# A change to a kernel

A Trainium2 kernel in Tile. Each change is traced through the code before it is run; then its result is given, and at the end why.

## The inputs

From the reference program:

~~~python
D_MODEL = 1024
BATCH = 1
SEQ = 256
DEPTH = 1
HEAD_DIM = 64
N_HEADS_MOBA = 8
N_HEADS_SB = 8
D_MOBA = N_HEADS_MOBA * HEAD_DIM
D_SB = N_HEADS_SB * HEAD_DIM
MOBA_BLOCK = 256
MOBA_TOP_K = 3
Q_CHUNK = 128
ROPE_THETA = 500000.0
ROPE_DIM = HEAD_DIM // 4
D_FF = 2816
FFN_RES = 0.5
EPS = 1e-6
D_IN = 3 * D_MOBA + 3 * D_SB + 2 * D_MODEL
NEG = -1e30
kernel_name = "hybrid_moba_stickbreaking_macaron"
_drawn_inputs = setup_inputs
def setup_inputs(seed: int = 0) -> dict:
    key = jax.random.key(seed)
    ks = jax.random.split(key, 18)
    def w(k, shape, fan_in):
        return jax.random.normal(k, shape, jnp.float32) * fan_in ** -0.5
    def gain(k):
        return 1.0 + 0.05 * jax.random.normal(k, (DEPTH, D_MODEL), jnp.float32)
    return {
        "x": jax.random.normal(ks[0], (BATCH, SEQ, D_MODEL), jnp.float32),
        "positions": jnp.broadcast_to(jnp.arange(SEQ, dtype=jnp.int32), (BATCH, SEQ)),
        "ffn1_norm": gain(ks[1]),
        "ffn1_w_gate": w(ks[2], (DEPTH, D_MODEL, D_FF), D_MODEL),
        "ffn1_w_up": w(ks[3], (DEPTH, D_MODEL, D_FF), D_MODEL),
        "ffn1_w_down": w(ks[4], (DEPTH, D_FF, D_MODEL), D_FF),
        "mix_norm": gain(ks[5]),
        "w_in": w(ks[6], (DEPTH, D_MODEL, D_IN), D_MODEL),
        "b_gate": 0.02 * jax.random.normal(ks[7], (DEPTH, 2 * D_MODEL), jnp.float32),
        "w_branch_moba": w(ks[8], (DEPTH, D_MOBA, D_MODEL), D_MOBA),
        "w_branch_sb": w(ks[9], (DEPTH, D_SB, D_MODEL), D_SB),
        "w_out": w(ks[10], (DEPTH, D_MODEL, D_MODEL), D_MODEL),
        "ffn2_norm": gain(ks[11]),
        "ffn2_w_gate": w(ks[12], (DEPTH, D_MODEL, D_FF), D_MODEL),
        "ffn2_w_up": w(ks[13], (DEPTH, D_MODEL, D_FF), D_MODEL),
        "ffn2_w_down": w(ks[14], (DEPTH, D_FF, D_MODEL), D_FF),
        "final_norm": 1.0 + 0.05 * jax.random.normal(ks[15], (D_MODEL,), jnp.float32),
    }
def setup_inputs(seed=0):
    import zlib
    import numpy as np
    out = dict(_drawn_inputs(seed))
    spreads = {}
    factors = {'b_gate': 8.0, 'ffn2_norm': 3.029}
    for name, (base, spread) in spreads.items():
        noise = np.random.default_rng([zlib.crc32(name.encode()), seed]).standard_normal(out[name].shape)
        drawn = base * np.exp(spread * noise) if base else spread * noise
        out[name] = __import__('jax').numpy.asarray(drawn.astype(out[name].dtype))
    for name, factor in factors.items():
        out[name] = (out[name] * factor).astype(out[name].dtype)
    return out
~~~

## The kernel

This version passes the check below.

~~~python
from contextlib import ExitStack
import concourse.bass as bass
import concourse.tile as tile
from concourse import mybir
from concourse.masks import make_identity
from concourse._compat import with_exitstack
F32 = mybir.dt.float32
F32R = mybir.dt.float32r
BF16 = mybir.dt.bfloat16
I32 = mybir.dt.int32
AF = mybir.ActivationFunctionType
ALU = mybir.AluOpType
AX = mybir.AxisListType
PSUM = bass.MemoryType.PSUM
P = 128
T = 256
D = 1024
FF = 2816
KD = D // P
FB = FF // 256
KF = FF // P
HD = 64
NH = 8
EPS = 1e-6
NEG = -1e30
CH = 2
N_TILES = 376
W_IN = FB * KD + 2 * KF
W_BR = W_IN + 10 * KD
W_OUT = W_BR + 16
W_FFN2 = W_OUT + 2 * KD
TAIL = 4
WB = 10
D_HIDDEN, D_HIDDEN0, D_TURN, D_READY, D_NORM0, D_NORM, D_MERGE = 6, 13, 8, 7, 9, 4, 5
D_FIRST = (1, 8)
N_WARM = 11
D_LANE = 9
D_MOBA = (5, 5, 7)
D_STICK = (7, 6, 6, 6)
AHEAD = 7
INV_FREQ = [
    float.fromhex(s)
    for s in (
        "0x1.0p+0", "0x1.8d275ep-3", "0x1.34119p-5", "0x1.ddee9cp-8",
        "0x1.72ba44p-10", "0x1.1f91fp-12", "0x1.be2188p-15", "0x1.5a0f4ep-17",
    )
]
def _inv_two_pi_pieces(n):
    from fractions import Fraction
    rest = 1 / Fraction(
        "6.283185307179586476925286766559005768394338798750211641949889184615632812572417997256"
    )
    out = []
    for _ in range(n):
        e = 0
        while rest * Fraction(2) ** e < 2048:
            e += 1
        piece = Fraction(int(rest * Fraction(2) ** e)) / Fraction(2) ** e
        out.append(float(piece))
        rest -= piece
    return out
TURNS = _inv_two_pi_pieces(5)
TWO_PI = 6.2831850
class Weave:
    def __init__(self):
        self.now = 0
        self.tasks = []
    def add(self, gen, delay=0, long=False):
        self.tasks.append([self.now + delay, gen, long])
    def begin(self, gen):
        self.add(gen, next(gen))
    def _step(self, task):
        try:
            d = next(task[1])
        except StopIteration:
            self.tasks.remove(task)
            return True
        task[0] = self.now + max(d, 1)
        return d > 0
    def tick(self):
        self.now += 1
        for task in sorted(self.tasks, key=lambda task: task[2]):
            if task[0] <= self.now and self._step(task) and task[2]:
                return
    def flush(self, long=False):
        while any(long or not task[2] for task in self.tasks):
            self.now += 1
            for task in list(self.tasks):
                if long or not task[2]:
                    self._step(task)
class Weights:
    def __init__(self, nc, pool, early, stream, gain, bufs, ahead):
        self.early = early
        self.nc, self.pool, self.stream, self.gain = nc, pool, stream, gain
        self.bufs, self.ahead = bufs, ahead
        self.loaded = self.ready = self.freed = self.at = 0
        self.raw, self.parts = {}, {}
    def load(self, n, tiles=0):
        n = min(n, N_TILES // CH)
        while self.loaded < n * CH + tiles:
            c, j = divmod(self.loaded, CH)
            if j == 0:
                nm = f"raw{c}"
                self.raw[c] = self.early(nm) if c < 6 else self.pool.tile([P, CH * 512], F32, name=nm, tag="raw", bufs=3)
            step = 1 if c < 4 else CH
            s = slice(j * 512, (j + step) * 512)
            self.nc.sync.dma_start(self.raw[c][:, s], self.stream[c, :, s])
            self.loaded += step
    def split(self):
        i = self.ready
        self.load(i // CH + 1)
        raw = self.raw[i // CH][:, i % CH * 512:i % CH * 512 + 512]
        hi = self.pool.tile([P, 512], F32R, name=f"wh{i}", tag="wh", bufs=self.bufs)
        lo = self.pool.tile([P, 512], F32R, name=f"wl{i}", tag="wl", bufs=self.bufs)
        g = self.gain(i)
        if g is None:
            self.nc.scalar.copy(hi, raw)
            self.nc.vector.tensor_sub(lo, raw, hi.bitcast(F32))
        else:
            self.nc.scalar.activation(hi, raw, AF.Copy, scale=g)
            self.nc.vector.scalar_tensor_tensor(lo, raw, g, hi.bitcast(F32), op0=ALU.mult, op1=ALU.subtract)
        self.parts[i] = hi, lo
        self.ready += 1
        if i % CH == CH - 1:
            del self.raw[i // CH]
            self.load(i // CH + 1 + 3)
    def pump(self):
        if self.ready < min(self.freed + self.bufs, self.at + self.ahead, N_TILES):
            self.split()
    def get(self, i):
        self.at = max(self.at, i)
        while self.ready <= i:
            assert self.ready < self.freed + self.bufs
            self.split()
        return self.parts[i]
    def done(self, i):
        assert i == self.freed
        self.freed += 1
        del self.parts[i]
@with_exitstack
def hybrid_layer_kernel(ctx, tc, x, xt, pos, gains, g_final, bgate, wstream, out):
    nc = tc.nc
    ctx.enter_context(tc.manual_schedule(engines={mybir.EngineType.PE, mybir.EngineType.SP}))
    ordered = ExitStack()
    ordered.enter_context(tc.manual_schedule())
    consts = ctx.enter_context(tc.tile_pool(name="consts", bufs=1))
    wpool = ctx.enter_context(tc.tile_pool(name="wpool", bufs=1))
    work = ctx.enter_context(tc.tile_pool(name="work", bufs=1))
    psum = ctx.enter_context(tc.tile_pool(name="psum", bufs=1, space=PSUM))
    def acc_bank(nm):
        return psum.tile([P, 512], F32, name=nm, tag="acc", bufs=3)
    def y_bank(nm):
        return psum.tile([P, 512], F32, name=nm, tag="y", bufs=1)
    def two_banks(nm):
        return psum.tile([P, 1024], F32, name=nm, tag="pr", bufs=2)
    def big(nm, dt=F32R):
        return work.tile([P, 1024], dt, name=nm, tag="big", bufs=24)
    def wide(nm, w=768):
        return work.tile([P, w], F32, name=nm, tag="f", bufs=4)
    def wide_r(nm):
        return work.tile([P, 768], F32R, name=nm, tag="r", bufs=4)
    def row512(nm):
        return work.tile([P, 512], F32, name=nm, tag="tok", bufs=4)
    h = [consts.tile([P, D], F32, name=f"h{t}") for t in range(2)]
    gk = consts.tile([P, 3 * KD], F32, name="gk")
    posi = consts.tile([P, 2], I32, name="posi")
    def gain(i):
        for n, (lo, hi) in enumerate(((0, FB * KD), (W_IN, W_BR), (W_FFN2, W_FFN2 + FB * KD))):
            if lo <= i < hi:
                k = n * KD + (i - lo) % KD
                return gk[:, k:k + 1]
        return None
    W = Weights(nc, wpool, lambda nm: big(nm, F32), wstream, gain, WB, AHEAD)
    xin = [big(f"xin{j}", F32) for j in range(2)]
    def load_x(k0, k1):
        s = slice(k0 % 4 * T, k0 % 4 * T + (k1 - k0) * T)
        nc.sync.dma_start(xin[k0 // 4][:, s], xt[:, k0 * T:k1 * T])
    load_x(0, 1)
    nc.sync.dma_start(gk, gains)
    W.load(0, 1)
    load_x(1, 2)
    W.load(1)
    load_x(2, 4)
    W.load(2)
    load_x(4, 6)
    W.load(2, 1)
    load_x(6, 8)
    W.load(3)
    nc.sync.dma_start(h[0], x[0:P, :])
    W.load(5)
    nc.sync.dma_start(h[1], x[P:T, :])
    W.load(6)
    nc.sync.dma_start(posi, pos)
    nc.scalar.preload_act_table_set("silu_and_others")
    zeros = consts.tile([P, P], BF16, name="zeros")
    nc.vector.memset(zeros, 0.0)
    ident = consts.tile([P, P], F32, name="ident")
    make_identity(nc, ident)
    identb = consts.tile([P, P], BF16, name="identb")
    nc.gpsimd.tensor_copy(identb, ident)
    mask_a = consts.tile([P, 2, P], BF16, name="mask_a")
    nc.gpsimd.memset(mask_a, 0.0)
    mask_b = consts.tile([P, 2, P], BF16, name="mask_b")
    nc.gpsimd.memset(mask_b, 0.0)
    for j in range(2):
        nc.gpsimd.affine_select(out=mask_a[:, j, :], in_=mask_a[:, j, :], compare_op=ALU.is_ge, fill=NEG,
                                base=0, pattern=[[-1, P]], channel_multiplier=1)
        nc.gpsimd.affine_select(out=mask_b[:, j, :], in_=mask_b[:, j, :], compare_op=ALU.is_gt, fill=NEG,
                                base=0, pattern=[[1, P]], channel_multiplier=-1)
    ones_f = wide("ones_f", 256)
    nc.gpsimd.memset(ones_f, -1.0)
    nc.gpsimd.affine_select(out=ones_f[:, 0:P], in_=ones_f[:, 0:P], compare_op=ALU.is_ge, fill=0.0,
                            base=0, pattern=[[-1, P]], channel_multiplier=1)
    sums = consts.tile([P, 2 * P], F32R, name="sums")
    nc.gpsimd.tensor_copy(sums, ones_f)
    tri, ones = sums[:, 0:P], sums[:, P:2 * P]
    warm = y_bank("warm")
    def keep_warm(n):
        for _ in range(n):
            nc.tensor.matmul(warm.rearrange("p (a b) -> p a b", b=P), zeros, zeros.unsqueeze(1).to_broadcast([P, 4, P]),
                             start=True, stop=True)
    weave = Weave()
    marks = {}
    def mm3(o, ah, al, w, first, last):
        wh, wl = w
        nc.tensor.matmul(o, ah, wh, start=first, stop=False)
        nc.tensor.matmul(o, ah, wl, start=False, stop=False)
        nc.tensor.matmul(o, al, wh, start=False, stop=last)
    def unit(o, a, w, first, last):
        mm3(o, a[0], a[1], w, first, last)
        weave.tick()
        W.pump()
    def split(dst_h, dst_l, src, hi_engine=None, rest=nc.vector):
        (hi_engine or nc.scalar.copy)(dst_h, src)
        rest.tensor_sub(dst_l, src, dst_h.bitcast(F32))
    def square(t, ms, cols):
        junk = work.tile([P, D], BF16, name=f"sq_{ms.name}", tag="junk", bufs=1)
        nc.scalar.activation(junk[:, cols], h[t][:, cols], AF.Square, scale=1.0 / 32.0, accum_out=ms)
    def inv_rms(t, nm, r):
        v = consts.tile([P, 4], F32, name=f"v_{nm}{t}")
        m, half, e = v[:, 0:1], v[:, 1:2], v[:, 2:3]
        square(t, m, slice(0, D))
        yield 2
        nc.vector.tensor_scalar(m, m, EPS, None, op0=ALU.add)
        nc.vector.tensor_scalar(r.bitcast(I32), m.bitcast(I32), -0.5, 1597463007.0, op0=ALU.mult, op1=ALU.add)
        nc.gpsimd.tensor_scalar(half, m, -0.5, None, op0=ALU.mult)
        for _ in range(3):
            newton(nc.gpsimd, r, half, e)
    def newton(g, r, half, e):
        g.tensor_scalar(e, r, r, half, op0=ALU.mult, op1=ALU.mult)
        g.tensor_scalar(r, e, 1.5, r, op0=ALU.add, op1=ALU.mult)
    class Normed:
        def __init__(self, t, nm):
            self.t, self.nm = t, nm
            self.parts = big(f"{nm}h{t}"), big(f"{nm}l{t}")
            self.r = consts.tile([P, 1], F32, name=f"r_{nm}{t}")
        def half(self, c, src=None):
            s = slice(c * 512, c * 512 + 512)
            src = h[self.t][:, s] if src is None else src
            tp = two_banks(f"tp_{self.nm}{self.t}{c}")[:, 0:512]
            for k in range(4):
                nc.tensor.transpose(tp[:, k * P:(k + 1) * P], src[:, k * P:(k + 1) * P], ident)
            split(self.parts[0][:, s], self.parts[1][:, s], tp)
        def rms(self):
            weave.begin(inv_rms(self.t, self.nm, self.r))
        def blk(self, k):
            return [q[:, k * P:(k + 1) * P] for q in self.parts]
    class Given(Normed):
        made = [big(f"x{q}{j}") for j in range(2) for q in "hl"]
        def __init__(self, t):
            self.t, self.nm = t, "x"
            self.r = consts.tile([P, 1], F32, name=f"r_x{t}")
        @classmethod
        def split(cls, k0, k1):
            s = slice(k0 % 4 * T, k0 % 4 * T + (k1 - k0) * T)
            j = k0 // 4
            split(cls.made[2 * j][:, s], cls.made[2 * j + 1][:, s], xin[j][:, s])
        def blk(self, k):
            o = k % 4 * T + self.t * P
            return [q[:, o:o + P] for q in self.made[k // 4 * 2:k // 4 * 2 + 2]]
    def lagged(n, lag):
        for k in range(n + lag):
            if k < n:
                yield 0, k
            if k >= lag:
                yield 1, k - lag
    def ffn(base, xn, nm, on_half, lag, last=False):
        hts = []
        def hidden(b, t, bank, shs):
            sh = wide(f"sh_{nm}{b}_{t}", 512)
            silu = nc.scalar.activation(sh[:, 0:256], bank[:, 0:256], AF.Silu, scale=xn[t].r)
            prod = nc.vector.scalar_tensor_tensor(sh[:, 256:512], bank[:, 256:512], xn[t].r, sh[:, 0:256],
                                                  op0=ALU.mult, op1=ALU.mult)
            marks["silu"], marks["prod"] = silu.ins, prod.ins
            shs[t] = sh
        def later(f, *args):
            f(*args)
            return
            yield
        def transpose_hidden(b, shs):
            tp = two_banks(f"htp_{nm}{b}")
            for j in range(2):
                for t in range(2):
                    nc.tensor.transpose(tp[:, j * 256 + t * P:j * 256 + (t + 1) * P],
                                        shs[t][:, 256 + j * P:256 + (j + 1) * P], ident)
            s = slice(b % 2 * 512, b % 2 * 512 + 512)
            split(hts[b // 2][0][:, s], hts[b // 2][1][:, s], tp[:, 0:512])
            return
            yield
        for b in range(FB):
            if b % 2 == 0:
                hts.append((big(f"hth_{nm}{b}"), big(f"htl_{nm}{b}")))
            if b == 1:
                ordered.close()
            banks = {}
            shs = [None, None]
            for t, k in lagged(KD, 2 if b else lag):
                if k == 0:
                    banks[t] = acc_bank(f"gu_{nm}{b}_{t}")
                i = base + b * KD + k
                unit(banks[t], xn[t].blk(k), W.get(i), k == 0, k == KD - 1)
                if t == 1:
                    W.done(i)
                if k == KD - 1:
                    weave.add(later(hidden, b, t, banks[t], shs), 0 if b else D_FIRST[t])
            weave.add(transpose_hidden(b, shs), D_HIDDEN if b else D_HIDDEN0)
        base += FB * KD
        banks = {}
        def out_bank(t, c):
            if (t, c) not in banks:
                if (t, c) != (1, 1):
                    banks[t, c] = acc_bank(f"dn_{nm}{t}{c}")
                else:
                    banks[t, c] = y_bank(f"dn_{nm}{t}{c}")
                    if last:
                        banks[t, c] = banks[t, c], two_banks(f"dn_{nm}{t}{c}b")
            return banks[t, c]
        def down(t, c, k, i, piece=None):
            o = k % 4 * 256 + t * P
            ht = [q[:, o:o + P] for q in hts[k // 4]]
            w = W.get(i)
            bank = out_bank(t, c)
            if (t, c) == (1, 1) and last:
                for j in range(2) if piece is None else (piece,):
                    mm3(bank[j][:, 0:256], *ht, [q[:, j * 256:j * 256 + 256] for q in w], k == 0, k == KF - 1)
                weave.tick()
                W.pump()
            else:
                unit(bank, ht, w, k == 0, k == KF - 1)
        def residual(t, c, piece=None):
            if piece is None:
                ps, s = banks[t, c][:, 0:512], slice(c * 512, c * 512 + 512)
            else:
                ps = banks[t, c][piece][:, 0:256]
                s = slice(c * 512 + piece * 256, c * 512 + piece * 256 + 256)
            nc.vector.scalar_tensor_tensor(h[t][:, s], ps, 0.5, h[t][:, s], op0=ALU.mult, op1=ALU.add)
        head = KF - TAIL
        for k in range(head):
            for c in range(2):
                for t in range(2):
                    down(t, c, k, base + 2 * k + c)
                W.done(base + 2 * k + c)
        weave.flush()
        if last:
            ordered.enter_context(tc.manual_schedule())
        for t in range(2):
            for c in range(2):
                pieces = (0, 1) if last and (t, c) == (1, 1) else (None,)
                for piece in pieces:
                    for k in range(head, KF):
                        i = base + 2 * head + c * TAIL + k - head
                        down(t, c, k, i, piece)
                        if t == 1 and piece in (None, 1):
                            W.done(i)
                    residual(t, c, piece)
                    on_half(t, c, piece)
    xn = [Given(t) for t in range(2)]
    keep_warm(N_WARM)
    Given.split(0, 1)
    W.split()
    Given.split(1, 2)
    W.split()
    Given.split(2, 4)
    W.split()
    def start():
        yield 1
        Given.split(4, 6)
        yield 1
        Given.split(6, 8)
        yield 1
        xn[0].rms()
        yield 6
        xn[1].rms()
    weave.add(start(), 1)
    cos = consts.tile([P, 2, 16], F32, name="cos")
    sin = consts.tile([P, 2, 16], F32, name="sin")
    def rope_tables():
        g = nc.vector
        pf = consts.tile([P, 2], F32, name="pf")
        with tc.issue_after(marks["prod"]):
            g.tensor_copy(pf, posi)
        ang = consts.tile([P, 8, 2], F32, name="ang")
        for i in range(8):
            g.tensor_scalar(ang[:, i, :], pf, INV_FREQ[i], None, op0=ALU.mult)
        yield 1
        ang2 = ang.rearrange("p i t -> p (i t)")
        ah = consts.tile([P, 16], F32R, name="ah")
        g.tensor_copy(ah, ang2)
        parts = consts.tile([P, 2, 16], F32, name="aparts")
        yield 1
        g.tensor_copy(parts[:, 0, :], ah.bitcast(F32))
        g.tensor_sub(parts[:, 1, :], ang2, ah.bitcast(F32))
        parts2 = parts.rearrange("p a b -> p (a b)")
        pr = consts.tile([P, 5, 32], F32, name="pr")
        yield 1
        for i, c in enumerate(TURNS):
            g.tensor_scalar(pr[:, i, :], parts2, c, None, op0=ALU.mult)
        pr2 = pr.rearrange("p a b -> p (a b)")
        rnd = consts.tile([P, 160], F32, name="rnd")
        yield 1
        for magic in (1.5 * 2.0 ** 34, 1.5 * 2.0 ** 23):
            g.tensor_scalar(rnd, pr2, magic, -magic, op0=ALU.add, op1=ALU.add)
            yield 1
            g.tensor_sub(pr2, pr2, rnd)
            yield 1
        f = consts.tile([P, 2, 16], F32, name="turns")
        f2 = f.rearrange("p a b -> p (a b)")
        g.tensor_add(f2, pr[:, 4, :], pr[:, 3, :])
        for i in (2, 1, 0):
            yield 1
            g.tensor_add(f2, f2, pr[:, i, :])
        sc = consts.tile([P, 2, 16], F32, name="sc_turns")
        yield 1
        g.tensor_add(sc[:, 0, :], f[:, 1, :], f[:, 0, :])
        yield 1
        g.tensor_scalar(sc[:, 1, :], sc[:, 0, :], 0.25, None, op0=ALU.add)
        sc2 = sc.rearrange("p a b -> p (a b)")
        magic = 1.5 * 2.0 ** 23
        yield 1
        g.tensor_scalar(rnd[:, 0:32], sc2, magic, -magic, op0=ALU.add, op1=ALU.add)
        yield 1
        g.tensor_sub(sc2, sc2, rnd[:, 0:32])
        trig = consts.tile([P, 2, 8, 2], F32, name="trig")
        yield 2
        nc.scalar.activation(trig.rearrange("p a i t -> p (a i t)"), sc2, AF.Sin, scale=TWO_PI)
        yield 2
        for t in range(2):
            for half in range(2):
                s = slice(half * 8, half * 8 + 8)
                g.tensor_copy(cos[:, t, s], trig[:, 1, :, t])
                g.tensor_scalar(sin[:, t, s], trig[:, 0, :, t], 1.0 if half else -1.0, None, op0=ALU.mult)
    weave.add(rope_tables(), 100)
    un = [None, None]
    def next_norm(dst, nm):
        def on_half(t, c, piece=None):
            def go():
                if dst[t] is None:
                    dst[t] = Normed(t, nm)
                dst[t].half(c)
                if c == 1:
                    dst[t].rms()
                return
                yield
            weave.add(go(), D_NORM if c else D_NORM0)
        return on_half
    ffn(0, xn, "f1", next_norm(un, "u"), 2)
    with tc.issue_after(marks["silu"]):
        nc.scalar.preload_act_table_set("natural_log_exp_and_others")
    rq = [consts.tile([P, 1], F32, name=f"rq{t}") for t in range(2)]
    def project(bi, evac):
        banks = {}
        for t, k in lagged(KD, KD if bi == 0 else 2):
            if k == 0:
                banks[t] = acc_bank(f"in{bi}_{t}")
                if bi == 0 and t == 1:
                    weave.flush()
            i = W_IN + bi * KD + k
            unit(banks[t], un[t].blk(k), W.get(i), k == 0, k == KD - 1)
            if t == 1:
                W.done(i)
            if k == KD - 1:
                evac(t, banks[t])
    def rotate(dst, t):
        d3 = dst.rearrange("p (h d) -> p h d", d=HD)
        t1 = work.tile([P, NH, 16], F32, name=f"t1_{dst.name}", tag="rot1", bufs=2)
        t2 = work.tile([P, NH, 16], F32, name=f"t2_{dst.name}", tag="rot2", bufs=2)
        g = nc.gpsimd
        g.tensor_mul(t1, d3[:, :, 0:16], cos[:, t, :].unsqueeze(1).to_broadcast([P, NH, 16]))
        g.tensor_mul(t2[:, :, 0:8], d3[:, :, 8:16], sin[:, t, 0:8].unsqueeze(1).to_broadcast([P, NH, 8]))
        g.tensor_mul(t2[:, :, 8:16], d3[:, :, 0:8], sin[:, t, 8:16].unsqueeze(1).to_broadcast([P, NH, 8]))
        marks["rot"] = g.tensor_add(d3[:, :, 0:16], t1, t2).ins
    def heads(b0, nm, res, rotary, diagonal):
        for j, which in enumerate("qk"):
            src = {}
            def evac(t, ps, j=j, which=which, src=src):
                dst = row512(f"{which}{nm}{t}")
                if j == 0:
                    if nm == "a":
                        nc.gpsimd.tensor_scalar(rq[t], un[t].r, 0.125, None, op0=ALU.mult)
                    nc.scalar.activation(dst, ps, AF.Copy, scale=rq[t])
                else:
                    nc.scalar.activation(dst, ps, AF.Copy, scale=un[t].r)
                if rotary:
                    rotate(dst, t)
                src[t] = dst
            def turn(which=which, src=src):
                tp = two_banks(f"{which}tp{nm}")
                for pr in range(4):
                    for t in range(2):
                        nc.tensor.transpose(tp[:, pr * 256 + t * P:pr * 256 + (t + 1) * P], src[t][:, pr * P:(pr + 1) * P], ident)
                if which != diagonal:
                    parts = big(f"{which}Th{nm}"), big(f"{which}Tl{nm}")
                    for c in range(2):
                        s = slice(c * 512, c * 512 + 512)
                        split(parts[0][:, s], parts[1][:, s], tp[:, s])
                    ready = [[q[:, pr * 256:(pr + 1) * 256] for q in parts] for pr in range(4)]
                else:
                    tp4 = tp.rearrange("p (c t) -> p c t", t=256)
                    for c in range(2):
                        for j in range(2):
                            rows = slice(j * HD, j * HD + HD)
                            dst = [q[rows].rearrange("p (c j t) -> p c j t", c=2, j=2)[:, :, j, :] for q in res["bd"][c]]
                            split(dst[0], dst[1], tp4[rows, c * 2:c * 2 + 2, :])
                    ready = [[q[:, pr % 2 * 512:pr % 2 * 512 + 512] for q in res["bd"][pr // 2]] for pr in range(4)]
                yield D_READY
                res[which] = ready
            if which == diagonal:
                res["bd"] = [(big(f"bdh{nm}{c}"), big(f"bdl{nm}{c}")) for c in range(2)]
                for c in range(2):
                    for q in res["bd"][c]:
                        for half in range(2):
                            q5 = q[half * HD:(half + 1) * HD].rearrange("p (c j t) -> p c j t", c=2, j=2)
                            nc.gpsimd.memset(q5[:, :, 1 - half, :].bitcast(F32), 0.0)
            project(b0 + j, evac)
            weave.add(turn(), D_TURN)
        vs = big(f"vh{nm}"), big(f"vl{nm}")
        def evac_v(t, ps):
            s = slice(t * 512, t * 512 + 512)
            nc.scalar.activation(vs[0][:, s], ps, AF.Copy, scale=un[t].r)
            nc.vector.scalar_tensor_tensor(vs[1][:, s], ps, un[t].r, vs[0][:, s].bitcast(F32),
                                           op0=ALU.mult, op1=ALU.subtract)
            if t == 1:
                res["v"] = [[q[:, s * 512:(s + 1) * 512] for q in vs] for s in range(2)]
        project(b0 + 2, evac_v)
    def pass3(o, a, b, first, last):
        for i, (p, q) in enumerate(((0, 0), (0, 1), (1, 0))):
            nc.tensor.matmul(o, a[p], b[q], start=first and i == 0, stop=last and i == 2, skip_group_check=True)
    def two(ap, w):
        return ap.rearrange("p (j w) -> p j w", w=w)
    def values(pr, v, w0, w1, y, nm):
        ps = y_bank(f"y_{nm}{pr}")
        ps2 = two(ps, 256)
        pc = slice(pr * P, pr * P + P)
        pass3(ps2, [q[:, pc] for q in v[0]], w0, True, False)
        pass3(ps2[:, :, 128:256], [q[:, pc] for q in v[1]], w1, False, True)
        cs = slice(pr * 256, pr * 256 + 256)
        for j in range(2):
            rows = slice(j * HD, j * HD + HD)
            split(y[0][rows, cs], y[1][rows, cs], ps[rows, j * 256:j * 256 + 256])
    def moba_pair(pr, a, y):
        while "q" not in a or "k" not in a:
            yield 0
        q, k = a["q"][pr], a["k"][pr]
        S = two_banks(f"S{pr}")
        pass3(S[:, 0:512], [e[:, 128:256] for e in q], k, True, False)
        nc.tensor.matmul(two(S[:, 0:512], 256)[:, :, 128:256], identb, mask_a, start=False, stop=True, skip_group_check=True)
        pass3(two(S[:, 512:768], 128), [e[:, 0:128] for e in q], [two(e, 256)[:, :, 0:128] for e in k], True, False)
        nc.tensor.matmul(two(S[:, 512:768], 128), identb, mask_a, start=False, stop=True, skip_group_check=True)
        st = consts.tile([P, 12], F32, name=f"st{pr}")
        nc.vector.reduce_max(st[:, 0:2], two(S[:, 0:512], 256), axis=AX.X, negate=True)
        nc.vector.reduce_max(st[:, 2:4], two(S[:, 512:768], 128), axis=AX.X, negate=True)
        p = wide(f"p{pr}")
        pieces = [slice(0, 256), slice(256, 512), slice(512, 640), slice(640, 768)]
        for i, s in enumerate(pieces):
            nc.scalar.activation(p[:, s], S[:, s], AF.Exp, bias=st[:, i:i + 1], accum_out=st[:, 4 + i:5 + i])
        yield D_MOBA[0]
        nc.vector.reciprocal(st[:, 8:12], st[:, 4:8])
        for i, s in enumerate(pieces):
            nc.vector.tensor_scalar(p[:, s], p[:, s], st[:, 8 + i:9 + i], None, op0=ALU.mult)
        yield D_MOBA[1]
        tp = two_banks(f"ptp{pr}")
        for i, o in enumerate((512, 0, 128, 640, 256, 384)):
            nc.tensor.transpose(tp[:, i * P:(i + 1) * P], p[:, o:o + P], ident)
        ph, pl = wide_r(f"ph{pr}"), wide_r(f"pl{pr}")
        split(ph, pl, tp[:, 0:768])
        yield D_MOBA[2]
        while "v" not in a:
            yield 0
        w = [two(e, 384) for e in (ph, pl)]
        values(pr, a["v"], [e[:, :, 0:256] for e in w], [e[:, :, 256:384] for e in w], y, "a")
    def stick_pair(pr, b, y):
        while "q" not in b or "k" not in b:
            yield 0
        q, k = b["q"][pr], b["k"][pr]
        z = two_banks(f"z{pr}")
        z0, z1 = two(z[:, 0:512], 256), two(z[:, 512:768], 128)
        pass3(z[:, 0:512], [e[:, 0:128] for e in k], q, True, False)
        nc.tensor.matmul(z0[:, :, 0:128], identb, mask_b, start=False, stop=False, skip_group_check=True)
        pass3(z1, [e[:, 128:256] for e in k], [two(e, 256)[:, :, 128:256] for e in q], True, False)
        nc.tensor.matmul(z1, identb, mask_b, start=False, stop=False, skip_group_check=True)
        zz = z[:, 0:768]
        e = wide(f"e{pr}")
        nc.scalar.activation(e, zz, AF.Abs)
        nc.scalar.activation(e, e, AF.Exp, scale=-1.0)
        nc.scalar.activation(e, e, AF.Ln, bias=1.0)
        yield D_STICK[0]
        sp = wide(f"sp{pr}")
        nc.vector.scalar_tensor_tensor(sp, zz, 0.0, e, op0=ALU.max, op1=ALU.add)
        sh, sl = wide_r(f"sh{pr}"), wide_r(f"sl{pr}")
        split(sh, sl, sp, nc.vector.tensor_copy)
        yield D_STICK[1]
        for i, s in enumerate((sh, sl)):
            s1 = two(s[:, 512:768], 128)
            nc.tensor.matmul(z[:, 0:512], tri, s[:, 0:512], start=False, stop=False, skip_group_check=True)
            nc.tensor.matmul(z1, tri, s1, start=False, stop=i == 1, skip_group_check=True)
            nc.tensor.matmul(z0[:, :, 128:256], ones, s1, start=False, stop=i == 1, skip_group_check=True)
        w = wide(f"w{pr}")
        marks["exp"] = nc.scalar.activation(w, zz, AF.Exp).ins
        yield D_STICK[2]
        wh, wl = wide_r(f"wwh{pr}"), wide_r(f"wwl{pr}")
        split(wh, wl, w, nc.vector.tensor_copy)
        yield D_STICK[3]
        while "v" not in b:
            yield 0
        values(pr, b["v"], [two(e[:, 0:512], 256) for e in (wh, wl)], [two(e[:, 512:768], 128) for e in (wh, wl)], y, "b")
    a, b, ys = {}, {}, {}
    def lane(j):
        while "q" not in a or "k" not in a:
            yield 0
        if j:
            yield D_LANE
        for pr in (j, j + 2):
            if "a" not in ys:
                ys["a"] = big("yah"), big("yal")
            yield from moba_pair(pr, a, ys["a"])
            yield 1
        for pr in (j, j + 2):
            if "b" not in ys:
                ys["b"] = big("ybh"), big("ybl")
            yield from stick_pair(pr, b, ys["b"])
            yield 1
    weave.add(lane(0), 36, long=True)
    weave.add(lane(1), 42, long=True)
    heads(0, "a", a, True, "k")
    heads(3, "b", b, False, "q")
    gates = {}
    for gi in range(4):
        bg = work.tile([P, 512], F32, name=f"bg{gi}", tag="bg", bufs=2)
        src = bgate[gi * 512:(gi + 1) * 512]
        with tc.issue_after(marks["rot"]):
            nc.gpsimd.dma_start(bg, bass.AP(tensor=src.tensor, offset=src.offset, ap=[[0, P], [1, 512]]))
        def evac_g(t, ps, gi=gi, bg=bg):
            if gi % 2 == 0:
                gates[gi // 2, t] = big(f"gate{gi}_{t}", F32)
            g = gates[gi // 2, t][:, gi % 2 * 512:gi % 2 * 512 + 512]
            nc.vector.scalar_tensor_tensor(g, ps, un[t].r, bg, op0=ALU.mult, op1=ALU.add)
        project(6 + gi, evac_g)
    merged = {(t, c): row512(f"m{t}{c}") for t in range(2) for c in range(2)}
    def yk(y, k, t):
        return [q[:, k * 256 + t * P:k * 256 + (t + 1) * P] for q in y]
    def gate_half(br, t, c):
        return gates[br, t][:, c * 512:c * 512 + 512]
    for c in range(2):
        banks = {}
        for t, k in lagged(4, 2):
            if k == 0:
                banks[t] = acc_bank(f"ba{t}{c}")
            i = W_BR + c * 4 + k
            unit(banks[t], yk(ys["a"], k, t), W.get(i), k == 0, k == 3)
            if t == 1:
                W.done(i)
        if c == 0:
            weave.flush(long=True)
            with tc.issue_after(marks["exp"]):
                for br in range(2):
                    for t in range(2):
                        nc.scalar.activation(gates[br, t], gates[br, t], AF.Sigmoid)
        for t in range(2):
            nc.vector.tensor_mul(merged[t, c], banks[t], gate_half(0, t, c))
    mn = [None, None]
    def merge(t, c, ps):
        mb = wide(f"mb{t}{c}", 512)
        nc.vector.tensor_mul(mb, ps, gate_half(1, t, c))
        nc.vector.tensor_add(merged[t, c], merged[t, c], mb)
        def go():
            if mn[t] is None:
                mn[t] = Normed(t, "m")
            mn[t].half(c, merged[t, c])
            return
            yield
        weave.add(go(), D_MERGE)
    for t in range(2):
        for c in range(2):
            ps = acc_bank(f"bb{t}{c}")
            for k in range(4):
                i = W_BR + 8 + c * 4 + k
                unit(ps, yk(ys["b"], k, t), W.get(i), k == 0, k == 3)
                if t == 1:
                    W.done(i)
            merge(t, c, ps)
    zn = [None, None]
    on_half = next_norm(zn, "z")
    for c in range(2):
        s = slice(c * 512, c * 512 + 512)
        for t in range(2):
            if (t, c) == (1, 0):
                weave.flush()
            ps = acc_bank(f"wo{t}{c}")
            for k in range(KD):
                i = W_OUT + c * KD + k
                unit(ps, mn[t].blk(k), W.get(i), k == 0, k == KD - 1)
                if t == 1:
                    W.done(i)
            nc.vector.tensor_add(h[t][:, s], ps, h[t][:, s])
            on_half(t, c)
    gB = big("gB", F32)
    with tc.issue_after(marks["rot"]):
        nc.gpsimd.dma_start(gB, bass.AP(tensor=g_final.tensor, offset=g_final.offset, ap=[[0, P], [1, D]]))
    fin = {}
    def finish(t, c, piece):
        if c == 0:
            fin[t] = (consts.tile([P, 8], F32, name=f"fin{t}"), big(f"hg{t}", F32), [])
            if t == 0:
                nc.scalar.preload_act_table_set("natural_log_exp_and_others")
        st, hg, done = fin[t]
        cols = slice(c * 512, c * 512 + 512) if piece is None else slice(c * 512 + piece * 256, c * 512 + piece * 256 + 256)
        n = len(done)
        done.append(cols)
        square(t, st[:, n:n + 1], cols)
        part, m, e, r = st[:, 4:5], st[:, 5:6], st[:, 6:7], st[:, 7:8]
        if cols.stop < D:
            return
        if n == 1:
            nc.vector.tensor_scalar(part, st[:, 0:1], EPS, None, op0=ALU.add)
        else:
            nc.vector.tensor_scalar(part, st[:, 0:1], st[:, 1:2], EPS, op0=ALU.add, op1=ALU.add)
        for s in done:
            nc.vector.tensor_mul(hg[:, s], h[t][:, s], gB[:, s])
        nc.scalar.activation(r, st[:, n:n + 1], AF.Ln, bias=part)
        nc.scalar.activation(r, r, AF.Exp, scale=-0.5)
        nc.vector.tensor_scalar(m, st[:, n:n + 1], part, -0.5, op0=ALU.add, op1=ALU.mult)
        newton(nc.vector, r, m, e)
        rows = slice(t * P, (t + 1) * P)
        o = [row512(f"o{t}{i}") for i in range(2)]
        nc.vector.tensor_scalar(o[0], hg[:, 0:512], r, None, op0=ALU.mult)
        nc.scalar.activation(o[1], hg[:, 512:1024], AF.Copy, scale=r)
        nc.sync.dma_start(out[rows, 0:512], o[0])
        nc.scalar.dma_start(out[rows, 512:1024], o[1])
    ffn(W_FFN2, zn, "f2", finish, KD, last=True)
    ordered.close()
def kernel(**inputs):
    import numpy as np
    import concourse.bacc as bacc
    from concourse.bass_utils import run_bass_kernel_spmd
    a = {k: np.asarray(v) for k, v in inputs.items()}
    def tiles(w, c0, c1):
        return [w[k * P:(k + 1) * P, c0:c1] for k in range(w.shape[0] // P)]
    def ffn_tiles(n):
        g, u, d = a[f"ffn{n}_w_gate"][0], a[f"ffn{n}_w_up"][0], a[f"ffn{n}_w_down"][0]
        res = []
        for b in range(FB):
            c0, c1 = b * 256, (b + 1) * 256
            res += [np.concatenate(z, axis=1) for z in zip(tiles(g, c0, c1), tiles(u, c0, c1))]
        halves = [tiles(d, 0, 512), tiles(d, 512, 1024)]
        for k in range(KF - TAIL):
            res += [halves[0][k], halves[1][k]]
        return res + halves[0][KF - TAIL:] + halves[1][KF - TAIL:]
    st = ffn_tiles(1)
    for b in range(10):
        st += tiles(a["w_in"][0], b * 512, (b + 1) * 512)
    wa, wb, wo = (a[n][0] for n in ("w_branch_moba", "w_branch_sb", "w_out"))
    for w in (wa, wb, wo):
        st += tiles(w, 0, 512) + tiles(w, 512, 1024)
    st += ffn_tiles(2)
    assert len(st) == N_TILES
    stream = np.ascontiguousarray(
        np.stack(st).reshape(N_TILES // CH, CH, P, 512).transpose(0, 2, 1, 3).reshape(N_TILES // CH, P, CH * 512))
    gains = np.ascontiguousarray(
        np.concatenate([a[n][0].reshape(KD, P) for n in ("ffn1_norm", "mix_norm", "ffn2_norm")]).T)
    arrays = {
        "x": np.ascontiguousarray(a["x"][0]),
        "xt": np.ascontiguousarray(a["x"][0].reshape(T, KD, P).transpose(2, 1, 0).reshape(P, KD * T)),
        "pos": np.ascontiguousarray(a["positions"][0].reshape(2, P).T),
        "gains": gains,
        "g_final": np.ascontiguousarray(a["final_norm"]),
        "bgate": np.ascontiguousarray(a["b_gate"][0]),
        "wstream": stream,
    }
    nc = bacc.Bacc("TRN2", target_bir_lowering=False, num_devices=1)
    aps = {n: nc.dram_tensor(f"in_{n}", v.shape, mybir.dt.from_np(v.dtype), kind="ExternalInput").ap()
           for n, v in arrays.items()}
    out = nc.dram_tensor("out_0", (T, D), F32, kind="ExternalOutput").ap()
    with tile.TileContext(nc) as tc:
        hybrid_layer_kernel(tc, *aps.values(), out)
    r = run_bass_kernel_spmd(nc, [{f"in_{n}": v for n, v in arrays.items()}], core_ids=[0])
    return r.results[0]["out_0"].reshape(1, T, D)
~~~

## The check

Each version is built for the chip and then run in the instruction-level simulator with its race detector on. The run must end, and the outputs must be finite and agree with the reference within bounds. A version can fail by a data race, a semaphore race, a deadlock, NaN or inf, wrong values, a read of memory that it has not written, or a refusal by the build. The simulator fills memory that was never written with NaN and refuses most reads of bytes that still belong to an earlier tile. Tile gives a tile its slot at its first write; tiles of one tag take their slots in the order in which the code first writes them, while other ready work may be reordered; a deadlock over slots is found when the kernel is built.

## Change 1, to the kernel above

~~~diff
--- before.py
+++ after.py
@@ -32,7 +32,9 @@
 TAIL = 4
 WB = 10
 D_HIDDEN, D_HIDDEN0, D_TURN, D_READY, D_NORM0, D_NORM, D_MERGE = 6, 13, 8, 7, 9, 4, 5
-D_FIRST = (1, 8)
+D_FIRST = (0, 8)
+D_RMS1 = 18
+AHEAD0 = 4
 N_WARM = 11
 D_LANE = 9
 D_MOBA = (5, 5, 7)
@@ -170,7 +172,7 @@
                 k = n * KD + (i - lo) % KD
                 return gk[:, k:k + 1]
         return None
-    W = Weights(nc, wpool, lambda nm: big(nm, F32), wstream, gain, WB, AHEAD)
+    W = Weights(nc, wpool, lambda nm: big(nm, F32), wstream, gain, WB, AHEAD0)
     xin = [big(f"xin{j}", F32) for j in range(2)]
     def load_x(k0, k1):
         s = slice(k0 % 4 * T, k0 % 4 * T + (k1 - k0) * T)
@@ -187,9 +189,8 @@
     load_x(6, 8)
     W.load(3)
     nc.sync.dma_start(h[0], x[0:P, :])
-    W.load(5)
+    W.load(6)
     nc.sync.dma_start(h[1], x[P:T, :])
-    W.load(6)
     nc.sync.dma_start(posi, pos)
     nc.scalar.preload_act_table_set("silu_and_others")
     zeros = consts.tile([P, P], BF16, name="zeros")
@@ -310,8 +311,9 @@
         for b in range(FB):
             if b % 2 == 0:
                 hts.append((big(f"hth_{nm}{b}"), big(f"htl_{nm}{b}")))
-            if b == 1:
+            if b == 2:
                 ordered.close()
+                W.ahead = AHEAD
             banks = {}
             shs = [None, None]
             for t, k in lagged(KD, 2 if b else lag):
@@ -389,7 +391,7 @@
         Given.split(6, 8)
         yield 1
         xn[0].rms()
-        yield 6
+        yield D_RMS1
         xn[1].rms()
     weave.add(start(), 1)
     cos = consts.tile([P, 2, 16], F32, name="cos")
~~~

### Trace

1. Hunks in order.
 - Constants: `D_FIRST` goes from (1, 8) to (0, 8); `D_RMS1 = 18` and `AHEAD0 = 4` are new.
 - `Weights` is built with look-ahead 4 rather than 7 (tags `wh`, `wl`, 10 slots each).
 - `W.load(6)` moves ahead of the `h[1]` load on the sync queue.
 - `ordered.close()` moves from b == 1 to b == 2 and sets `W.ahead = AHEAD`; this happens in both ffn calls.
 - `start()` yields `D_RMS1` rather than 6 between `xn[0].rms()` and `xn[1].rms()`; this touches `r_x1`, `v_x1` and the junk tile.

2. Look-ahead. `pump` splits only while `ready < min(freed + bufs, at + ahead, N_TILES)`. With 4 the bound is merely lower. Three tiles are split before the ffn, and `get(i)` splits up to i itself when `self.ready <= i`. Its assertion `self.ready < self.freed + self.bufs` needs ready below freed + 10. With lag 2, t = 0 runs at most two tiles past t = 1, so there is ample room. Each `wh`/`wl` tile is still split before its matmuls are emitted.

3. Load order. Chunks 0 to 5 use `self.early(nm)`, which is `big`: raw0 to raw5, two `xin` and four `made` tiles make 12 of 24 slots. `W.load(6)` after `W.load(3)` loads chunks 3, 4 and 5. `h[1]` is still loaded ahead of every emitted reader, so Tile can order those readers behind its DMA. Nothing is lost here.

4. Longer manual ordering. Could an `acc` slot now be awaited by something emitted later? There are three slots. Block 0 takes two and gu_f11_0 the third at unit 17. gu_f11_1, at unit 20, needs the slot of gu_f10_0, whose reader `hidden(0,0)` must be emitted earlier. gu_f12_0, at unit 33, needs the slot of gu_f10_1, read by `hidden(0,1)`. The exact ticks of those readers follow.

5. Weave clock. Each `unit` ticks once, and no tick precedes the first unit. `weave.add(start(), 1)` at now = 0 makes start due at 1.
 - Tick 1: it reaches the first `yield 1`, due 2.
 - Tick 2: split(4,6), due 3.
 - Tick 3: split(6,8), due 4.
 - Tick 4: `xn[0].rms()` emits the square; `begin` adds inv_rms0 with delay 2, due 6. start yields 18, due 22.
 - Tick 6: inv_rms0 writes `r_x0`.
 - Tick 22: `xn[1].rms()` emits its square; inv_rms1 is appended to `tasks`, due 24. start ends.
 - Tick 24: inv_rms1 would write `r_x1` by `nc.vector.tensor_scalar(r.bitcast(I32), ...)`.

6. Consumers in block 0, with lag 2 and KD = 8. Units are (0,0), (0,1), (0,2), (1,0), (0,3), (1,1), and so on. (0,7) is unit 13 and (1,7) is unit 16.
 - `hidden(0,0)` is added at now = 13 with delay 0 and runs at tick 14. `r_x0` dates from tick 6, so `D_FIRST[0] = 0` closes.
 - `hidden(0,1)` is added at now = 16 with delay 8, due 24.
 
 Step 4 closes with this: the bank readers come at 14 and 24, before units 20 and 33.

7. Tick 24 has both tasks due. Which runs first? `sorted(self.tasks, key=lambda task: task[2])` sorts on `long` only, False for both, and Python's sort is stable, so list order decides. `hidden(0,1)` was appended after unit 16, transpose_hidden next (due 29), and inv_rms1 only during tick 22. The list is rope_tables, hidden(0,1), transpose_hidden, inv_rms1. Hence `hidden(0,1)` emits first: `nc.scalar.activation(sh[:, 0:256], bank[:, 0:256], AF.Silu, scale=xn[t].r)` with t = 1.

8. Does anything write `r_x1` earlier? It is a fresh tile, `consts.tile([P, 1], F32, name=f"r_x{t}")`, in `Given.__init__`. Only inv_rms writes it, first at its Newton seed after `yield 2`. No memset exists. Dependencies follow the order of emission, so the Silu gets no edge on a write emitted after it, and the tile has no slot yet at that read. With the old yield of 6, the write came at tick 12, well before 24.

9. Remaining places: rope_tables at tick 100 uses `marks["prod"]`, first set at tick 14. In ffn2, `ordered` was already emptied, so closing it again does nothing; `W.ahead = AHEAD` keeps 7.

10. Weighing. The order in step 7 is fixed while the kernel is traced, so it holds on every schedule. The forecast is that the Silu of block 0, row half 1, reads `r_x1` before any write: a read of unwritten memory. Should it surface otherwise, a builder refusal or NaN are the next candidates.

Verdict before the run: it reads memory that it has not written, or goes out of bounds (chance of passing: 4 in 100).

### Result

The version read memory that it had not written, or went out of bounds.

~~~text
RuntimeError: Attempt to read data for sbuf tensor r_x1_139 (id: 30) accessed memory that's uninitialized
~~~

## Trying a fix

Steps 5 to 8 found this fault: `r_x1_139` in the message is the tile `r_x1`, whose first write falls at tick 24, behind `hidden(0,1)` in the same tick. `D_RMS1 = 18` sets it off. The seed must be emitted before tick 24; a shorter yield supplies that and still postpones the second norm.

~~~diff
--- before.py
+++ after.py
@@ -34,5 +34,5 @@
 D_HIDDEN, D_HIDDEN0, D_TURN, D_READY, D_NORM0, D_NORM, D_MERGE = 6, 13, 8, 7, 9, 4, 5
 D_FIRST = (0, 8)
-D_RMS1 = 18
+D_RMS1 = 16
 AHEAD0 = 4
 N_WARM = 11
~~~

With 16, the square of row half 1 is emitted at tick 20 and the seed and Newton steps at tick 22, two ticks before `hidden(0,1)`. In ffn2 `r_z0` is written before its first unit and `r_z1` at tick 6 of it, ahead of readers at 9 and 24. The patch adds no tile. The remaining risk is a slot deadlock under the longer manual order, but the `acc` and `f` readers precede their successors, so a pass is likely. Chance of passing: 93 in 100.

The patched version passed the check.

The run confirms that a write emitted at tick 22 cures the fault: it is now emitted before the Silu, so Tile makes the Silu wait for it. The patched version was not run on a chip. It gives up two ticks of the postponement of the second norm and keeps 10 of the 12 that the change added. It passed with the load order and the longer manual ordering in place, but no run tested either alone. The printed code shows no other place to mend.

## Why change 1 failed

The deciding rule comes from the code: `Weave` emits tasks that are due in one tick, and whose `long` is False, in list order, and a read already emitted cannot wait for a write emitted later. The message names the tensor but not the reader; the Silu of `hidden(0,1)` is likely the one. Before the change, `yield 6` protected these lines by putting the write at tick 12.

A chip would be harmed too (not run): the code gives the activation no wait on the write, so it would scale by whatever bytes lay there.

The trace in hindsight. The forecast was right by the right cause. Steps 5 to 8 decided it, and they hold on a recount: the ticks 4, 22 and 24, the units 13 and 16, the list order, and tick 12 for the old yield. The accumulator slots of step 4 recount as well. The failing run does not name the reading instruction, so step 10's choice of the Silu stays likely. The patched version keeps the load order and the longer manual ordering and passed. No step leaned on left-out lines.

To carry over. When a delay constant in a hand-made task weave grows, count the ticks of the writer and of every reader of its tile, and where they tie, read the sort key and the list order to see which is emitted first.
